# A change to a kernel

A Trainium2 kernel in raw Bass. Each change is traced through the code before it is run; then its result is given, and at the end why.

## The inputs

From the reference program:

~~~python
D_MODEL = 2048
BATCH = 1
SEQ = 256
DEPTH = 1
N_META = 16
CONV_CH = D_MODEL
CONV_WIDTH = 31
GLA_HEADS = 4
GLA_DK = D_MODEL // 2 // GLA_HEADS
GLA_DV = D_MODEL // GLA_HEADS
GLA_GATE_RANK = 16
GLA_TAU = 16.0
GLA_CHUNK = 64
PEER_HEADS = 8
PEER_NKEYS = 128
PEER_N = PEER_NKEYS * PEER_NKEYS
PEER_DK = 256
PEER_TOPK = 16
PEER_TOKEN_BLOCK = 128
EPS = 1e-6
COL_CONV = 2 * CONV_CH
COL_Q = GLA_HEADS * GLA_DK
COL_K = GLA_HEADS * GLA_DK
COL_V = GLA_HEADS * GLA_DV
COL_R = GLA_HEADS * GLA_DV
COL_A = GLA_GATE_RANK
COL_MERGE = 2 * D_MODEL
COL_TOTAL = COL_CONV + COL_Q + COL_K + COL_V + COL_R + COL_A + COL_MERGE
N_MEM = 256
N_MIXERS = 2
EXPAND = 2
INNER = EXPAND * D_MODEL
XA_HEADS = 4
XA_WIDTH = INNER // 4
XA_DIM = XA_WIDTH // XA_HEADS
MIX_WIDTH = INNER - XA_WIDTH
DN_HEAD_DIM = 128
DN_V_HEADS = MIX_WIDTH // DN_HEAD_DIM
DN_QK_HEADS = DN_V_HEADS // 2
DN_QK_WIDTH = DN_QK_HEADS * DN_HEAD_DIM
DN_CONV = 4
DN_CHUNK = 64
SB_HEAD_DIM = 128
SB_BLOCK = 128
def setup_inputs(seed=0):
    out = dict(first_inputs(seed))
    for name, value in second_inputs(seed + 1).items():
        if name != "x":
            out[name + "_2"] = value
    return out
def setup_inputs(seed=0):
    import zlib
    import numpy as np
    out = dict(_drawn_inputs(seed))
    spreads = {}
    factors = {'conv_ln_g': 2.966,
     'conv_ln_b': 3.087,
     'gla_norm_g': 3.449,
     'norm_g_2': 3.802,
     'mem_norm_g_2': 8.0,
     'xa_q_norm_g_2': 8.0,
     'xa_k_norm_g_2': 8.0,
     'dn_out_norm_g_2': 6.136}
    for name, (base, spread) in spreads.items():
        noise = np.random.default_rng([zlib.crc32(name.encode()), seed]).standard_normal(out[name].shape)
        drawn = base * np.exp(spread * noise) if base else spread * noise
        out[name] = __import__('jax').numpy.asarray(drawn.astype(out[name].dtype))
    for name, factor in factors.items():
        out[name] = (out[name] * factor).astype(out[name].dtype)
    return out
~~~

## The kernel

This version passes the check below. Parts that the changes do not touch are left out, as marked.

~~~python
import itertools
import math
from contextlib import ExitStack, contextmanager
import concourse.bass as bass
from concourse import mybir
F32 = mybir.dt.float32
U32 = mybir.dt.uint32
ALU = mybir.AluOpType
ACT = mybir.ActivationFunctionType
AX = mybir.AxisListType
ds = bass.ds
P = 128
D = 2048
KT = D // P
TX = 256
NM = 16
T = NM + TX
MT = TX // P
EPS = 1e-6
PW = 256
RING = 4
TPP = PW // P
BANKS = 8
BANK = 512
# ... lines 25 to 27 left out
GH, GDK, GDV, GRANK = 4, 256, 512, 16
# ... lines 29 to 32 left out
C_A = C_R + GH * GDV
C_MERGE = C_A + GRANK
QKT = GH * GDK // P
GC = 128
GTAU = 16.0
GSUB = 16
PH, NKEY, PTOP = 8, 128, 16
# ... lines 40 to 44 left out
CQKV = 2 * KH * DH + VH * DH
C_AB = CQKV
C_XQ = CQKV + 2 * VH
# ... lines 48 to 51 left out
INNER = 2 * D
# ... lines 53 to 56 left out
                     ("gla_norm_g", 16), ("norm2_g", 16)):
    PAR[_name] = (0, _at, _rows)
    _at += _rows
_at = 0
for _name, _rows in (("mem_norm_g_2", 16), ("norm_g_2", 16), ("xa_q_norm_g_2", 2), ("xa_k_norm_g_2", 2),
# ... lines 62 to 67 stand in the diff
    def sem(name):
        handle = nc.alloc_semaphore(name=name)
        scopes[-1].append(handle)
        return handle
    @contextmanager
    def phase():
        with ExitStack() as c:
            scopes.append([])
# ... lines 76 to 85 left out
    with outer:
        def tensor(name, shape, dt=F32):
            return outer.enter_context(nc.sbuf_tensor(name, shape, dt))
        PS = outer.enter_context(nc.psum_tensor("PS", [P, BANKS, BANK], F32))
        ring = tensor("ring", [P, RING, KT, PW])
# ... lines 91 to 103 left out
        slot_loaded = [sem(f"slot_loaded{s}") for s in range(RING)]
        tile_ready = sem("tile_ready")
        def load_turn(sp, source, i, g0):
            for s in range(RING):
                sp.wait_ge(tile_ready, TPP * (g0 + s + 1) + i * TPI)
                sp.dma_start(ring[:, s, :, :], source(s, i)).then_inc(slot_loaded[s], 16)
        def panels(w, first):
            return lambda s, i: w[first + s + i * RING]
        wout_panel, wq_panel = panels(a["w_out"], 0), panels(a["peer_wq"], 0)
        G_WO, G_WQ, G_DN = 0, 8, 16
        WQ_END = TPI + TPP * G_DN
        def spot(at, *shape):
            return shaped(mem[:, at:at + math.prod(shape)], shape)
        def ring_spot(at, *shape):
# ... lines 118 to 135 stand in the diff
        rT, bT, S = spot(16896, KT, TX), spot(20992, NT, T), spot(23168, NT, GDV)
        kd, qe, qs = spot(27264, NT, GC), spot(28288, NT, GC), spot(29312, NT, GC)
        kdt, vt, o_tok = spot(30336, NT, P), spot(31360, GH, GDV), spot(33408, GH, GDV)
        ref, dec = spot(35456, NT, NSUB), spot(35520, NT, 1)
        ssn, rsn = spot(35528, GH), spot(35532, 2, GH)
        h_tok, mem_tok = spot(0, MT, D), spot(16640, MT, D)
        keyT, grow = spot(31488, 2 * PH, P), spot(33536, D)
        x_in, m_in, k_in, g_in = (sem(n) for n in ("x_in", "mem_in", "keys_in", "norm2_in"))
        xtok, sq, cw = spot(16896, MT, D), spot(4096, D), spot(7168, CONV_W * KT)
        metaT, metaQ, scale_of = spot(20992, KT, NM), spot(21248, KT, NM), spot(21504, T)
        by_row, meta_sum = spot(21776, MT, P), spot(22032, NM)
        gate, hp, acc = spot(16896, 4, T), spot(17984, 4, HPAD + T), spot(19128, 4, TX)
        sums, ls, sqb = spot(20152, 2, TX), spot(23168, NT, T), spot(23168, KT, TX)
        wa2, wal = mem[0:GRANK, 31360:32384], spot(32384, KT, GRANK)
        alT, keep = mem[0:GRANK, 32640:32640 + T], spot(32912, T)
        kdm, ss = spot(33408, NT, NM), spot(35540, 3, MT)
        gm, prod = spot(30336, 4, TX), spot(20992, 4, TX)
        TRI = NT // 2 * GSUB * NSUB * (NSUB + 1) // 2
        ks_f = [ring_spot(10240 + half * TRI, TRI) for half in range(2)]
        attS, vm = ring_spot(10240 + 2 * TRI, GH, GC), ring_spot(10752 + 2 * TRI, KT, NM)
        caus, stat = ring_spot(11008 + 2 * TRI, GC), ring_spot(11136 + 2 * TRI, 2, TX)
        assert 11136 + 2 * TRI + 2 * TX <= 4 * 4096
        mu, rstd = stat[:, 0, :], stat[:, 1, :]
        def ks(half, sub):
            w = (sub + 1) * GSUB
# ... lines 161 to 166 stand in the diff
            (meta_in, x0_in, x1_in, xt_in, par_in, tap_in, wal_in, id_done, consts, masks, sq_done, sq_dve, rt_done, rs_done,
             by_row_ready, meta_sums, rows_done, scale_ready, xs_done, tile_fin,
# ... lines 169 to 175 stand in the diff
                "z_ready", "z_out", "lg", "z_chain", "b_ready", "diffs", "exps", "muls", "kq_out", "v_out", "r_out",
# ... lines 177 to 183 stand in the diff
                def _(sp):
                    sp.dma_start(metaT, a["meta_turned"]).then_inc(meta_in, 16)
                    sp.dma_start(par[:, :, :], a["params"][:, 0:2, :]).then_inc(par_in, 16)
                    sp.dma_start(xtok[:, 0, :], a["x"][0, 0:P, :]).then_inc(x0_in, 16)
                    sp.dma_start(xtok[:, 1, :], a["x"][0, P:2 * P, :]).then_inc(x1_in, 16)
                    sp.dma_start(xT, a["tokens_turned"]).then_inc(xt_in, 16)
# ... lines 190 to 203 stand in the diff
                            for m in range(MT):
                                sp.dma_start(mem_tok[:, m, :], a["mem_2"][0, m * P:(m + 1) * P, :]).then_inc(m_in, 16)
# ... lines 206 to 212 stand in the diff
                def _(pool):
                    nc.gpsimd.memset(ones[:, :], 1.0).then_inc(id_done, 1)
                    nc.gpsimd.memset(eps_c[:, :], EPS).then_inc(id_done, 1)
                    pool.wait_ge(id_done, 2)
                    nc.gpsimd.affine_select(out=ident[:, :], in_=ones[:, :], compare_op=ALU.is_equal, fill=0.0,
# ... lines 218 to 224 left out
                    nc.gpsimd.memset(keep[:, NM:T].rearrange("p (c n) -> p c n", n=GC)[:, :, 0:1], 0.0).then_inc(consts, 1)
# ... lines 226 to 228 left out
                    for k in range(KT):
                        pool.wait_ge(taps_done, conv_done(k))
                        if k == 0:
                            nc.gpsimd.tensor_copy(sums[:, 0, :], conv_y[:, 0, :]).then_inc(lsum, 1)
                        else:
                            pool.wait_ge(lsum, k)
                            nc.gpsimd.tensor_tensor(sums[:, 0, :], sums[:, 0, :], conv_y[:, k, :], ALU.add).then_inc(lsum, 1)
                    pool.wait_ge(squared, 1)
                    for k in range(1, KT):
                        if k > 1:
# ... lines 239 to 244 stand in the diff
                    def bank_free(n):
                        kind, t = first[n]
                        if kind == "a":
                            pe.wait_ge(glu, t + 1)
                        elif kind == "b":
                            pe.wait_ge(gate_ready, t + 1)
                        elif kind == "k":
                            pe.wait_ge(kq_out, t + 1)
                        elif kind == "q":
                            pe.wait_ge(kq_out, NT + t + 1)
                        elif kind == "v":
                            pe.wait_ge(v_out, 2 * t + 2)
                        elif kind == "r":
                            pe.wait_ge(r_out, t + 1)
                        elif kind == "m":
                            pe.wait_ge(m_out, t + 1)
                        elif kind == "y":
                            pe.wait_ge(y_out, t + 1)
                        elif kind == "g":
                            pe.wait_ge(m_out, KT + t + 1)
                        else:
                            pe.wait_ge(o_mul, t + 1)
                    def stream(upto):
                        for n in range(at[0], upto):
                            kind, t = first[n]
                            pe.wait_ge(ft_in[slot_of[n]], 16 * (nth_in[n] + 1))
                            if n >= 4:
                                bank_free(n - 4)
                            if t == 0 and kind == "y":
                                pe.wait_ge(conv_act, KT)
                            if t == 0 and kind == "o":
                                pe.wait_ge(ot_out, MT * KT)
                            wide = kind in "abkv"
                            for k in range(KT):
                                if n == 0:
                                    pe.wait_ge(xs_done, k + 1)
                                if wide:
                                    x = xT[:, k, :]
                                elif kind == "y":
                                    x = conv_y[:, k, :]
                                elif kind == "o":
# ... lines 286 to 295 stand in the diff
                            last = nc.tensor.matmul(PS[0:GRANK, 0, 0:T], wal[:, k, :], xT[:, k, :], start=(k == 0),
                                                    stop=(k == KT - 1))
                        last.then_inc(al_ready, 1)
                    def decays(half):
# ... lines 300 to 303 left out
                        for t in range(4 * half, 4 * half + 4):
                            nc.tensor.matmul(PS[:, t % 4, 0:T], wa2[:, t * P:(t + 1) * P], alT, start=True,
# ... lines 306 to 326 left out
                    def state_products(n, half, L):
                        if half == 0:
                            pe.wait_ge(vt_out, n + 1)
                            pe.wait_ge(kt_out, n + 1)
                            if n:
                                pe.wait_ge(o_out, GH)
# ... lines 333 to 336 left out
                        last.then_inc(s_done, 1)
# ... lines 338 to 349 left out
                    def outputs(n):
# ... lines 351 to 354 left out
                        else:
                            pe.wait_ge(ot_out, KT)
# ... lines 357 to 360 left out
                        last.then_inc(o_done, 1)
                    def out_transposes(n):
                        pe.wait_ge(o_out, GH * (n + 1))
# ... lines 364 to 368 left out
                        last.then_inc(ot_done, 1)
# ... lines 370 to 372 left out
                    nc.tensor.matmul(PS[:, 0, 0:NM], ones[:, :], meta_sum, start=True, stop=True).then_inc(meta_sums, 1)
# ... lines 374 to 385 left out
                    pe.wait_ge(z_out, NT)
# ... lines 387 to 412 left out
                    stream(76)
                    state_products(1, 1, GC)
                    stream(77)
                    v_transposes(2, lambda e: vT[:, e, GC:2 * GC], GC)
                    stream(78)
                    scores(1, 0)
                    stream(79)
                    scores(1, 1)
                    stream(82)
                    out_transposes(0)
                    stream(84)
# ... lines 424 to 430 stand in the diff
                    def evict_to(upto):
                        for n in range(at[0], upto):
                            kind, t = first[n]
                            src = PS[:, 4 + n % 4, :]
                            if kind not in "yo":
                                act.wait_ge(tile_fin, n + 1)
                            if kind == "k":
                                nc.scalar.activation(kq[:, t, :], src[:, 0:T], ACT.Copy).then_inc(kq_out, 1)
                            elif kind == "q":
                                nc.scalar.activation(kq[:, NT + t, NM:T], src[:, 0:TX], ACT.Copy).then_inc(kq_out, 1)
                            elif kind == "v":
                                nc.scalar.activation(vm[:, t, :], src[:, 0:NM], ACT.Copy).then_inc(v_out, 1)
# ... lines 443 to 460 stand in the diff
                        act.wait_ge(kt_done, n + 1)
                        nc.scalar.activation(kdt[0:L, :, :], PS[0:L, 0:2, :].rearrange("p b (t n) -> p (b t) n", n=P),
                                             ACT.Copy).then_inc(kt_out, 1)
                    def vt_evict(n, L):
                        act.wait_ge(vt_done, n + 1)
                        nc.scalar.activation(vt[0:L, :, :], PS[0:L, 0:4, :], ACT.Copy).then_inc(vt_out, 1)
                    def o_norm(n):
                        act.wait_ge(o_done, n + 1)
                        if n:
                            act.wait_ge(ot_done, n)
                        for h in range(GH):
                            nc.scalar.activation(o_tok[:, h, :], PS[:, h, :], ACT.Square, accum_out=ssn[:, h:h + 1]).then_inc(o_squares, 1)
                        act.wait_ge(o_squares, GH * (n + 1))
                        nc.scalar.activation(rsn[:, 0, :], ssn, ACT.Sqrt, bias=eps_c[:, :], scale=1.0 / GDV).then_inc(o_roots, 1)
                    def o_evict(n):
                        act.wait_ge(o_inv, n + 1)
                        for h in range(GH):
                            nc.scalar.activation(o_tok[:, h, :], PS[:, h, :], ACT.Copy, scale=rsn[:, 1, h:h + 1]).then_inc(o_out, 1)
# ... lines 479 to 481 left out
                    nc.scalar.activation(scale_of[:, 0:NM], PS[:, 0, 0:NM], ACT.Sqrt, bias=eps_c[:, :], scale=1.0 / D).then_inc(rt_done, 1)
# ... lines 483 to 486 left out
                    nc.scalar.activation(ss[:, 1, :], ss[:, 0, :], ACT.Sqrt, bias=eps_c[:, :], scale=1.0 / D).then_inc(rt_done, 1)
                    act.wait_ge(rows_done, 1)
                    nc.scalar.activation(scale_of[:, NM:T], PS[:, 1, 0:TX], ACT.Copy).then_inc(scale_ready, 1)
                    for j in range(KT):
                        act.wait_ge(tile_fin, 2 * j + 2)
                        if j >= 4:
                            act.wait_ge(glu, j - 3)
                        nc.scalar.activation(gate[:, j % 4, :], PS[:, 4 + (2 * j + 1) % 4, 0:T], ACT.Sigmoid).then_inc(gate_ready, 1)
                    act.wait_ge(al_ready, 1)
                    nc.scalar.activation(alT, PS[0:GRANK, 0, 0:T], ACT.Copy).then_inc(al_out, 1)
# ... lines 497 to 503 left out
                    act.wait_ge(z_out, NT)
# ... lines 505 to 520 left out
                    nc.scalar.activation(sqb, conv_y, ACT.Square).then_inc(squared, 1)
                    evict_to(52)
                    act.wait_ge(var_done, 1)
                    nc.scalar.activation(rstd, PS[:, 1, 0:TX], ACT.Sqrt, bias=eps_c[:, :], scale=1.0 / D).then_inc(root, 1)
                    evict_to(54)
                    act.wait_ge(normed, 1)
                    for k in range(KT):
                        nc.scalar.activation(conv_y[:, k, :], conv_y[:, k, :], ACT.Silu, bias=pcol("conv_ln_b", k),
                                             scale=pcol("conv_ln_g", k)).then_inc(conv_act, 1)
# ... lines 530 to 536 left out
                    act.wait_ge(s_done, 2)
# ... lines 538 to 540 left out
                    evict_to(74)
# ... lines 542 to 546 left out
                    fade(ks_f[1], ks_f[1], exps)
                    fade(qe, bT[:, :, NM + GC:T], exps)
                    evict_to(77)
                    act.wait_ge(s_done, 4)
                    vt_evict(2, GC)
# ... lines 552 to 558 stand in the diff
                    def evict_to(upto):
                        for n in range(at[0], upto):
                            kind, t = first[n]
                            src = PS[:, 4 + n % 4, 0:TX]
                            if kind == "y":
# ... lines 564 to 578 stand in the diff
                            dve.wait_ge(taps_done, conv_done(j - 4))
                        nc.vector.tensor_tensor(hp[:, j % 4, HPAD:], PS[:, 4 + 2 * j % 4, 0:T], gate[:, j % 4, :],
                                                ALU.mult).then_inc(glu, 1)
                    def chunk_diffs(n):
                        t0 = NM + n * GC
# ... lines 584 to 587 left out
                        dve.wait_ge(zchain, 2 + NT + n)
                        for sub in range(NSUB):
                            w = (sub + 1) * GSUB
                            r = ref[:, :, sub:sub + 1]
                            for half in range(2):
                                tt = slice(NT // 2 * half, NT // 2 * (half + 1))
                                nc.vector.tensor_tensor(ks(half, sub), r[:, tt, :].broadcast_to([P, NT // 2, w]), b[:, tt, 0:w],
                                                        ALU.subtract).then_inc(diffs, 1)
# ... lines 596 to 609 left out
                    def mask(n, half):
# ... lines 611 to 613 left out
                        if n and half == 0:
                            dve.wait_ge(o_done, 1)
                        for sub in range(NSUB):
                            w = (sub + 1) * GSUB
                            cols = slice(sub * GSUB, w)
# ... lines 619 to 622 left out
                    def o_inverse(n):
                        dve.wait_ge(o_roots, n + 1)
                        nc.vector.reciprocal(rsn[:, 1, :], rsn[:, 0, :]).then_inc(o_inv, 1)
                    def state(n, half):
                        dve.wait_ge(s_done, 2 * n + half + 1)
# ... lines 628 to 634 left out
                    def out_evict(n):
                        dve.wait_ge(ot_done, n + 1)
                        if n == 0:
                            dve.wait_ge(r_out, KT)
                        for e in range(KT):
                            cols = slice(n * GC, (n + 1) * GC)
                            nc.vector.scalar_tensor_tensor(oT[:, e, cols], PS[:, e // 4, (e % 4) * P:(e % 4 + 1) * P],
                                                           pcol("gla_norm_g", e), rT[:, e, cols], ALU.mult, ALU.mult).then_inc(ot_out, 1)
# ... lines 643 to 645 left out
                    nc.vector.tensor_reduce(meta_sum, metaQ.rearrange("p k n -> p n k"), axis=AX.X, op=ALU.add).then_inc(sq_dve, 1)
# ... lines 647 to 651 left out
                    nc.vector.reciprocal(scale_of[:, 0:NM], scale_of[:, 0:NM]).then_inc(rs_done, 1)
# ... lines 653 to 662 left out
                    for k in range(KT):
                        nc.vector.scalar_tensor_tensor(xT[:, k, :], xT[:, k, :], pcol("norm1_g", k), scale_of, ALU.mult,
                                                       ALU.mult).then_inc(xs_done, 1)
# ... lines 666 to 672 left out
                    for g in range(KT // 2):
                        dve.wait_ge(glu, 2 * g + 2)
                        for tap in range(CONV_W):
                            for j in (2 * g, 2 * g + 1):
                                src = hp[:, j % 4, tap:tap + TX]
# ... lines 678 to 691 left out
                    nc.vector.scalar_tensor_tensor(bT, bT, 0.0, ls, ALU.min, ALU.subtract).then_inc(zchain, 1)
                    dve.wait_ge(zchain, 1)
                    for t in range(NT):
                        nc.vector.tensor_tensor_scan(bT[:, t, :], keep, bT[:, t, :], 0.0, ALU.mult, ALU.add).then_inc(zchain, 1)
                    dve.wait_ge(zchain, 1 + NT)
                    nc.vector.tensor_tensor(kdm, bT[:, :, NM - 1:NM].broadcast_to([P, NT, NM]), bT[:, :, 0:NM],
                                            ALU.subtract).then_inc(diffs, 1)
                    nc.vector.tensor_tensor(kd, bT[:, :, NM + GC - 1:NM + GC].broadcast_to([P, NT, GC]), bT[:, :, NM:NM + GC],
                                            ALU.subtract).then_inc(diffs, 1)
                    chunk_diffs(0)
                    dve.wait_ge(mean_done, 1)
                    nc.vector.tensor_scalar(mu, PS[:, 0, 0:TX], 1.0 / D, None, ALU.mult).then_inc(mu_ready, 1)
                    dve.wait_ge(mu_ready, 1)
                    nc.vector.tensor_tensor(conv_y, conv_y, mu.unsqueeze(1).broadcast_to([P, KT, TX]), ALU.subtract).then_inc(centred, 1)
                    dve.wait_ge(exps, 7)
                    dve.wait_ge(kq_out, 2 * NT)
                    nc.vector.tensor_tensor(kdm, kdm, kq[:, 0:NT, 0:NM], ALU.mult).then_inc(muls, 1)
                    nc.vector.tensor_tensor(kd, kd, kq[:, 0:NT, NM:NM + GC], ALU.mult).then_inc(muls, 1)
# ... lines 710 to 717 left out
                    nc.vector.tensor_tensor(conv_y, conv_y, rstd.unsqueeze(1).broadcast_to([P, KT, TX]), ALU.mult).then_inc(normed, 1)
# ... lines 719 to 734 left out
                    mask(1, 1)
                    evict_to(82)
                    out_evict(0)
                    evict_to(84)
# ... lines 739 to 745 stand in the diff
        CG, GU, KU, UT, BANKS_U, PG, PB = D - CD, D - CU, CU // P, 4, 4, 4, 3
        W0, W1 = ring_spot(0, NKEY // LO, P, LO), spot(4096, NKEY // LO, P, LO)
        weights_of = (W0, W1)
        Ug = spot(20736, US, GU)
# ... lines 750 to 753 left out
        sq_tok, memT = spot(20736, MT, D), spot(4096, KT, TX)
# ... lines 755 to 761 left out
        NKV, KVB, MPS = 8, (3, 5), KU // 2
# ... lines 763 to 769 left out
        first, second = spot(34560, OS, NKEY), spot(34560 + OS * NKEY, OS, NKEY)
# ... lines 771 to 778 left out
        kx_dram = nc.dram_tensor("memory_keys", (P, XH * XD // P, TX), F32).ap()
        vx_dram = nc.dram_tensor("memory_values", (P, MT, XH * XD), F32).ap()
        mem_dram = nc.dram_tensor("memory_turned", (P, KT, TX), F32).ap()
        pick_dram = nc.dram_tensor("second_keys", (MT, P, P), F32).ap()
        kx_in, vx_in = sem("memory_keys_in"), sem("memory_values_in")
# ... lines 784 to 805 left out
        wt_in = [sem(f"wt_in{s}") for s in range(WS)]
        ab_in = sem("wab_in")
# ... lines 808 to 836 left out
        with phase() as c:
            (f_in, h_added, h_squares, ht_done, ht_out, m_squares, m_roots,
# ... lines 839 to 844 left out
             nt_out, pool_step, dve_step, pe_step) = (sem("p_" + n) for n in (
# ... lines 846 to 858 left out
            u_in = [sem(f"u_in{s}") for s in range(US)]
            vg_in = [sem(f"vg_in{s}") for s in range(GS)]
# ... lines 861 to 864 left out
            with nc.Block() as block:
                @block.sync
                def _(sp):
# ... lines 868 to 892 left out
                    def kv_out(p):
                        sp.wait_ge(kv_taken, 2 * (p + 1))
                        to = kx_dram[:, 2 * p:2 * p + 2, :] if p < NKV // 2 else vx_dram[:, :, (p - NKV // 2) * PW:(p - NKV // 2 + 1) * PW]
# ... lines 896 to 981 left out
                def _(pe):
# ... lines 983 to 1113 left out
                    def dense(i, m):
# ... lines 1115 to 1118 left out
                        for at in range(0, CD, BANK):
                            w = min(BANK, CD - at)
                            to = PS[:, 2 * m + at // BANK, :] if w == BANK else PS[:, 4 + m, 0:w]
# ... lines 1122 to 1328 left out
                def _(dve):
# ... lines 1330 to 1352 left out
                    def search(n):
                        m, h = divmod(n, PH)
                        src = score_t(n).rearrange("p (s k) -> p s k", s=2)
# ... lines 1356 to 1561 left out
        tiles = [("x", 48 + t, 48 + t) for t in range(8)]
# ... lines 1563 to 1576 left out
        before = [{kind: sum(1 for x in tiles[:n] if x[0] == kind) for kind in "xcz"} for n in range(NTILE + 1)]
# ... lines 1578 to 1634 left out
        def pair(x):
            return x.unsqueeze(2).broadcast_to([P, QG, VG // QG, P])
# ... lines 1637 to 1647 left out
        with phase() as c:
# ... lines 1649 to 1663 left out
            with nc.Block() as block:
# ... lines 1665 to 1729 left out
                def _(pe):
# ... lines 1731 to 1822 left out
                    for i in range(NG):
# ... lines 1824 to 1837 left out
                        for l in range(LEV):
                            for m in range(MT):
# ... lines 1840 to 1844 left out
                                for h in range(VG):
                                    to = PS[:, m, h * P:(h + 1) * P]
# ... lines 1847 to 1918 left out
                    ks = [list(range(KT)), [k for k in range(KT) if k not in late] + late]
# ... lines 1920 to 2108 left out
                def _(dve):
                    at = [0]
                    def evict(n):
                        kind, wt, dst = tiles[n]
                        had = before[n][kind]
                        if kind == "c":
                            src, to = bank_of(n), dacc[:, had % 4, :]
# ... lines 2116 to 2194 left out
                    for i in range(NG):
# ... lines 2196 to 2199 left out
                        else:
                            dve.wait_ge(o_done, 2 * i)
                        rows = decay[:, i % 2, :, :]
                        dve.wait_ge(decay_in[i % 2], 16 * (i // 2 + 1))
                        for m in range(MT):
                            nc.vector.tensor_tensor(dT[:, m, :, :], rows[:, :, m * P:(m + 1) * P], cast4(colg(0, m, i)),
                                                    ALU.subtract).then_inc(d_ready, 1)
                            dve.wait_ge(d_ready, i * 5 + (2 * m + 1))
                            nc.vector.scalar_tensor_tensor(dT[:, m, :, :], dT[:, m, :, :], 0.0,
                                                           mneg.unsqueeze(1).broadcast_to([P, VG, P]), ALU.min,
                                                           ALU.add).then_inc(d_ready, 1)
                        nc.vector.tensor_tensor(kdl[:, :, :], rows[:, :, P - 1:P], colg(0, 0, i), ALU.subtract).then_inc(d_ready, 1)
# ... lines 2212 to 2224 left out
                        for m in range(MT):
                            dve.wait_ge(p_done, i * (LEV * MT) + (m + 1))
                            nc.vector.tensor_tensor(YT[:, m, :, :], idb, No[:, m, :, :], ALU.subtract).then_inc(fixed, 1)
                            dve.wait_ge(p_out, i * (LEV * MT) + (m + 1))
                            nc.vector.tensor_tensor(Y[:, m, :, :], idb, Pb[:, m, :, :], ALU.subtract).then_inc(y_out, 1)
# ... lines 2230 to 2238 left out
                        for l in range(1, LEV):
                            for m in range(MT):
# ... lines 2241 to 2247 left out
                                ins.then_inc(y_out, 1)
# ... lines 2249 to 2261 left out
                        nc.vector.tensor_tensor(vt[:, 1, :, :], vt[:, 1, :, :], u[:, 1, :, :], ALU.subtract).then_inc(r_ready, 1)
# ... lines 2263 to 2270 left out
                    for i in range(4):
                        for cg in range(2):
                            for m in range(MT):
                                dve.wait_ge(tile_ready, WQ_END + i * TPI + 4 * cg + 2 + m + 1)
                                xc = x1[:, m, i * 2 * PW + cg * PW:i * 2 * PW + (cg + 1) * PW]
                                nc.vector.tensor_tensor(xc, xc, PS[:, cg * MT + m, 0:PW], ALU.add).then_inc(o2_taken, 1)
# ... lines 2277 to 2281 left out
def kernel(**inputs):
# ... lines 2283 to 2297 left out
    given["peer_keys"] = np.concatenate([given.pop(name)[0].transpose(2, 0, 1) for name in ("peer_k1", "peer_k2")], axis=1)
    dn, w2 = given.pop("dn_w_in_2")[0], given.pop("w_out_2")[0]
    peer_v = given.pop("peer_v")[0]
    w_in, w_co, w_go = (given.pop(name)[0] for name in ("w_in", "w_conv_out", "w_gla_out"))
# ... lines 2302 to 2310 stand in the diff
    for name, (t, at, rows) in PAR.items():
        par[:, t, at:at + rows] = (given[name] if name == "norm2_g" else given.pop(name)).reshape(rows, P).T
    given["params"] = par
    given["conv_taps"] = given.pop("conv_w")[0].reshape(CONV_W * KT, P).T
    given["dn_taps"] = given.pop("dn_conv_w_2")[0].reshape(-1, P).T
# ... lines 2316 to 2319 left out
    wide = np.concatenate([dn[:, 0:CQKV], dn[:, C_XQ:]], axis=1)
    given["dn_tiles"] = wide.reshape(KT, P, -1, P).transpose(2, 1, 0, 3)
# ... lines 2322 to 2333 left out
~~~

## The check

Each version is built for the chip and then run in the instruction-level simulator with its race detector on. The run must end, and the outputs must be finite and agree with the reference within bounds. A version can fail by a data race, a semaphore race, a deadlock, NaN or inf, wrong values, a read of memory that it has not written, or a refusal by the build. The simulator fills memory that was never written with NaN and refuses most reads of bytes that still belong to an earlier tile.

## Change 1, to the kernel above

~~~diff
--- before.py
+++ after.py
@@ -62,6 +62,14 @@
                      ("dn_out_norm_g_2", 1)):
     PAR[_name] = (1, _at, _rows)
     _at += _rows
+def first_order():
+    tiles = [x for j in range(KT) for x in (("a", j), ("b", j))]
+    tiles += [("k", t) for t in range(QKT)] + [("q", t) for t in range(QKT)]
+    tiles += [("v", t) for t in range(KT)] + [("r", t) for t in range(KT)]
+    tiles += [x for t in range(4) for x in (("m", t), ("y", t))]
+    tiles += [(kind, t + j) for t in range(4, KT, 2) for kind in "my" for j in range(2)]
+    tiles += [(kind, t + j) for t in range(0, KT, 2) for kind in "go" for j in range(2)]
+    return tiles
 def build(nc, a, out):
     outer = ExitStack()
     scopes = [[]]
@@ -118,18 +126,22 @@
             return shaped(ring_f[:, at:at + math.prod(shape)], shape)
         ring_f = ring[:, :, :, :].rearrange("p s k n -> p (s k n)")
         NT, NSUB = 2 * GH, GC // GSUB
-        FS = 5
-        first = [x for j in range(KT) for x in (("a", j), ("b", j))]
-        first += [("k", t) for t in range(NT)] + [("q", t) for t in range(NT)]
-        first += [("v", t) for t in range(KT)] + [("r", t) for t in range(KT)]
-        first += [x for t in range(KT) for x in (("m", t), ("y", t))]
-        first += [x for t in range(KT) for x in (("g", t), ("o", t))]
+        FS = 6
+        first = first_order()
         NF = len(first)
-        LATE = NF - 9
-        slot_of = [n % FS if n < LATE else 2 + (n - LATE) % 3 for n in range(NF)]
+        N0, KH2 = 88, KT // 2
+        NPAIRS = (NF - N0) // 2
+        LATE = NF - 8
+        slot_of = [n % 5 if n < N0 else (3 + n - N0) % FS if n < LATE else (3, 4, 5, 2)[(n - LATE) % 4] for n in range(NF)]
         nth_in = [slot_of[:n].count(slot_of[n]) for n in range(NF)]
         last_in = [max([j for j in range(n) if slot_of[j] == slot_of[n]], default=-1) for n in range(NF)]
-        wslot = ring_spot(0, FS, KT, P)
+        FREE01 = max(n for n in range(NF) if slot_of[n] < 2) + 1
+        wslots = [ring_spot(2048 * s if s < 5 else 13312, KT, P) for s in range(FS)]
+        tsum = ring_spot(10240, 3, KH2, P)
+        pair_out = ring_spot(15360, 2, 4, P)
+        pair_u = [spot(20736 + 512 * s, 4, P) for s in range(2)]
+        sum_x = [spot(23168 + 1024 * i, KH2, P) for i in range(4)]
+        sum_y = [spot(at, KH2, P) for at in (27264, 28288, 22016, 29312)]
         conv_y, oT, xT = spot(0, KT, TX), spot(4096, KT, TX), spot(8192, KT, T)
         vT, mixT = oT, spot(12544, KT, TX)
         kq = spot(12544, 2 * NT, T)
@@ -161,6 +173,12 @@
             at = NT // 2 * GSUB * sub * (sub + 1) // 2
             return ks_f[half][:, at:at + NT // 2 * w].rearrange("p (t n) -> p t n", n=w)
         TAPS = 2 * CONV_W
+        Y_END = first.index(("y", KT - 1)) + 1
+        def quarter(kind, m, k):
+            ks = slice(k * KH2, (k + 1) * KH2)
+            if kind in "mg":
+                return xT[:, ks, NM + m * P:NM + (m + 1) * P]
+            return (conv_y if kind == "y" else oT)[:, ks, m * P:(m + 1) * P]
         def conv_done(j):
             return TAPS * (j // 2) + TAPS - 1 + j % 2
         with phase() as c:
@@ -169,7 +187,7 @@
              gate_ready, glu, taps_done, pad_done, al_ready, al_out, z_ready, z_out, lg, zchain, b_ready, diffs, exps, muls,
              kq_out, v_out, r_out, m_out, y_out, o_mul, o_add, lsum, mean_done, mu_ready, centred, squared, qsum, var_done,
              root, rstd_ready, normed, conv_act, kt_done, kt_out, vt_done, vt_out, s_done, s_out, att_done, att_out, o_done,
-             o_squares, o_roots, o_inv, o_out, ot_done, ot_out) = (sem("f_" + n) for n in (
+             o_squares, o_roots, o_inv, o_out, ot_done, ot_out, s_made, t_made, product_fin, first_out, paired) = (sem("f_" + n) for n in (
                 "meta_in", "x0_in", "x1_in", "xT_in", "par_in", "tap_in", "wal_in", "id_done", "consts", "masks", "sq_done", "sq_dve",
                 "rt_done", "rs_done", "by_row", "meta_sums", "rows_done", "scale_ready", "xT_scaled",
                 "tile_fin", "gate_ready", "glu", "taps_done", "pad_done", "al_ready", "al_out",
@@ -177,7 +195,7 @@
                 "m_out", "y_out", "o_mul", "o_add", "lsum", "mean_done", "mu_ready", "centred", "squared", "qsum", "var_done", "root",
                 "rstd_ready", "conv_normed", "conv_act", "k_transposed", "kdt_out", "v_transposed", "vt_out", "state_done",
                 "state_out", "att_done", "att_out", "go_done", "go_squares", "go_roots", "go_inverse", "go_out",
-                "o_transposed", "oT_out"))
+                "o_transposed", "oT_out", "operand_sums", "weight_sums", "product_fin", "first_product_out", "paired"))
             ft_in = [sem(f"ft_in{s}") for s in range(FS)]
             with nc.Block() as block:
                 @block.sync
@@ -190,14 +208,16 @@
                     for n in range(NF):
                         if last_in[n] >= 0:
                             sp.wait_ge(tile_fin, last_in[n] + 1)
-                        sp.dma_start(wslot[:, slot_of[n], :, :], a["first_tiles"][n]).then_inc(ft_in[slot_of[n]], 16)
+                        if slot_of[n] == 5 and nth_in[n] == 0:
+                            sp.wait_ge(o_done, 2)
+                        sp.dma_start(wslots[slot_of[n]], a["first_tiles"][n]).then_inc(ft_in[slot_of[n]], 16)
                         if n == 1:
                             sp.dma_start(cw, a["conv_taps"]).then_inc(tap_in, 16)
                             sp.dma_start(dcw[:, :], a["dn_taps"]).then_inc(tap_in, 16)
                             sp.dma_start(wal, a["w_alow"]).then_inc(wal_in, 16)
                             sp.dma_start(wa2, a["w_alpha2"][0]).then_inc(wal_in, 16)
-                        if n == LATE - 3:
-                            sp.wait_ge(tile_fin, first.index(("y", KT - 1)) + 1)
+                        if n == NF - 12:
+                            sp.wait_ge(tile_fin, Y_END)
                             for m in range(MT):
                                 sp.dma_start(h_tok[:, m, :], a["x"][0, m * P:(m + 1) * P, :]).then_inc(x_in, 16)
                             sp.wait_ge(ot_out, MT * KT)
@@ -206,7 +226,7 @@
                             sp.dma_start(keyT, a["peer_keys"]).then_inc(k_in, 16)
                             sp.dma_start(grow, a["norm2_g"][0:1, :].broadcast_to([P, D])).then_inc(g_in, 16)
                     for s in range(RING):
-                        sp.wait_ge(tile_fin, LATE - 3 if s == 0 else NF)
+                        sp.wait_ge(tile_fin, FREE01 if s == 0 else NF)
                         sp.dma_start(ring[:, s, :, :], wout_panel(s, 0)).then_inc(slot_loaded[s], 16)
                     sp.wait_ge(tap_in, 32)
                 @block.gpsimd
@@ -239,6 +259,21 @@
                             pool.wait_ge(qsum, k - 1)
                         nc.gpsimd.tensor_tensor(sums[:, 1, :], sqb[:, 0, :] if k == 1 else sums[:, 1, :], sqb[:, k, :],
                                                 ALU.add).then_inc(qsum, 1)
+                    def operand_sums(i, kind, s):
+                        nc.gpsimd.tensor_tensor(s[0], quarter(kind, 1, 0), quarter(kind, 1, 1), ALU.add).then_inc(s_made, 1)
+                        nc.gpsimd.tensor_tensor(s[2], quarter(kind, 0, 0), quarter(kind, 1, 0), ALU.subtract).then_inc(s_made, 1)
+                        pool.wait_ge(s_made, 4 * i + 1)
+                        nc.gpsimd.tensor_tensor(s[1], s[0], quarter(kind, 0, 0), ALU.subtract).then_inc(s_made, 1)
+                        pool.wait_ge(s_made, 4 * i + 3)
+                        nc.gpsimd.tensor_tensor(s[3], quarter(kind, 0, 1), s[1], ALU.subtract).then_inc(s_made, 1)
+                    pool.wait_ge(o_done, 2)
+                    pool.wait_ge(xs_done, KT)
+                    operand_sums(0, "m", sum_x)
+                    pool.wait_ge(conv_act, KT)
+                    operand_sums(1, "y", sum_y)
+                    pool.wait_ge(tile_fin, Y_END)
+                    pool.wait_ge(ot_out, MT * KT)
+                    operand_sums(2, "o", sum_y)
                 @block.tensor
                 def _(pe):
                     at = [0]
@@ -286,10 +321,40 @@
                                     x = oT[:, k, :]
                                 else:
                                     x = xT[:, k, NM:T]
-                                last = nc.tensor.matmul(PS[:, 4 + n % 4, 0:T if wide else TX], wslot[:, slot_of[n], k, :], x,
+                                last = nc.tensor.matmul(PS[:, 4 + n % 4, 0:T if wide else TX], wslots[slot_of[n]][:, k, :], x,
                                                         start=(k == 0), stop=(k == KT - 1))
                             last.then_inc(tile_fin, 1)
                         at[0] = upto
+                    def product(bank, at, w, x):
+                        for k in range(KH2):
+                            last = nc.tensor.matmul(PS[:, bank, at * P:(at + 1) * P], w[:, k, :], x[:, k, :], start=(k == 0),
+                                                    stop=(k == KH2 - 1))
+                        return last
+                    def pair(q):
+                        n = N0 + 2 * q
+                        kind, t = first[n]
+                        b0, b1 = 2 * (q % 4), 2 * (q % 4) + 1
+                        wa, wb = wslots[slot_of[n]], wslots[slot_of[n + 1]]
+                        s = sum_x if kind in "mg" else sum_y
+                        pe.wait_ge(ft_in[slot_of[n]], 16 * (nth_in[n] + 1))
+                        if q >= 4:
+                            pe.wait_ge(paired, 4 * (q - 3))
+                        elif q == 0:
+                            pe.wait_ge(ot_out, MT * KT)
+                        elif q >= 2:
+                            bank_free(N0 - 8 + 2 * q)
+                            bank_free(N0 - 7 + 2 * q)
+                        product(b0, 0, wa[:, 0:KH2, :], quarter(kind, 0, 0))
+                        pe.wait_ge(t_made, 4 * q + 2)
+                        pe.wait_ge(s_made, 4 if kind in "mg" else 8 if kind == "y" else 12)
+                        product(b0, 2, wb[:, 0:KH2, :], s[2])
+                        product(b0, 3, tsum[:, 0, :, :], s[0]).then_inc(product_fin, 1)
+                        pe.wait_ge(t_made, 4 * q + 3)
+                        product(b0, 1, tsum[:, 1, :, :], s[1]).then_inc(product_fin, 1)
+                        pe.wait_ge(t_made, 4 * q + 4)
+                        product(b1, 1, tsum[:, 2, :, :], quarter(kind, 1, 1)).then_inc(product_fin, 1)
+                        product(b1, 0, wa[:, KH2:KT, :], quarter(kind, 0, 1)).then_inc(tile_fin, 1)
+                        product(b1, 2, wb[:, KH2:KT, :], s[3]).then_inc(tile_fin, 1)
                     def low_rank():
                         pe.wait_ge(wal_in, 32)
                         for k in range(KT):
@@ -424,7 +489,9 @@
                     outputs(1)
                     stream(86)
                     out_transposes(1)
-                    stream(NF)
+                    stream(N0)
+                    for q in range(NPAIRS):
+                        pair(q)
                 @block.scalar
                 def _(act):
                     at = [2 * KT]
@@ -443,18 +510,22 @@
                                 nc.scalar.activation(vT[:, t, :], src[:, NM:T], ACT.Copy).then_inc(v_out, 1)
                             elif kind == "r":
                                 nc.scalar.activation(rT[:, t, :], src[:, 0:TX], ACT.Silu).then_inc(r_out, 1)
-                            elif kind in "mg":
-                                if kind == "m":
-                                    if t == 0:
-                                        act.wait_ge(s_done, 4)
-                                    elif t >= 4:
-                                        act.wait_ge(y_out, t - 3)
-                                elif t < 4:
-                                    act.wait_ge(y_out, KT - 3 + t)
-                                else:
-                                    act.wait_ge(o_mul, t - 3)
+                            elif kind == "m":
+                                if t == 0:
+                                    act.wait_ge(s_done, 4)
                                 nc.scalar.activation(gm[:, t % 4, :], src[:, 0:TX], ACT.Sigmoid).then_inc(m_out, 1)
                         at[0] = max(upto, at[0])
+                    def pair_gate(q):
+                        kind, t = first[N0 + 2 * q]
+                        act.wait_ge(paired, 4 * (q + 1))
+                        if kind == "m":
+                            act.wait_ge(y_out, t - 2)
+                        elif t < 4:
+                            act.wait_ge(y_out, KT - 2 + t)
+                        else:
+                            act.wait_ge(o_mul, t - 2)
+                        nc.scalar.activation(gm[:, t % 4:t % 4 + 2, :], pair_out[:, 0, :, :].rearrange("p (a b) n -> p a (b n)", b=MT),
+                                             ACT.Sigmoid).then_inc(m_out, 2)
                     def fade(x, src, by):
                         nc.scalar.activation(x, src, ACT.Exp, scale=1.0 / GTAU).then_inc(by, 1)
                     def kt_evict(n, L):
@@ -552,7 +623,14 @@
                     evict_to(84)
                     o_norm(1)
                     o_evict(1)
-                    evict_to(NF)
+                    evict_to(N0)
+                    for q in range(NPAIRS):
+                        act.wait_ge(product_fin, 3 * q + 2)
+                        if q >= 2:
+                            act.wait_ge(paired, 4 * (q - 1))
+                        nc.scalar.activation(pair_u[q % 2][:, 0, :], PS[:, 2 * (q % 4), 0:P], ACT.Copy).then_inc(first_out, 1)
+                        if q % 2 == 0:
+                            pair_gate(q)
                 @block.vector
                 def _(dve):
                     at = [0]
@@ -564,15 +642,53 @@
                                 dve.wait_ge(tile_fin, n + 1)
                                 dve.wait_ge(m_out, t + 1)
                                 nc.vector.tensor_tensor(mixT[:, t, :], src, gm[:, t % 4, :], ALU.mult).then_inc(y_out, 1)
-                            elif kind == "o":
-                                dve.wait_ge(tile_fin, n + 1)
-                                dve.wait_ge(m_out, KT + t + 1)
-                                if t >= 4:
-                                    dve.wait_ge(o_add, t - 3)
-                                nc.vector.tensor_tensor(prod[:, t % 4, :], src, gm[:, t % 4, :], ALU.mult).then_inc(o_mul, 1)
-                                dve.wait_ge(o_mul, t + 1)
-                                nc.vector.tensor_tensor(mixT[:, t, :], mixT[:, t, :], prod[:, t % 4, :], ALU.add).then_inc(o_add, 1)
                         at[0] = max(upto, at[0])
+                    def weight_sums(q):
+                        n = N0 + 2 * q
+                        wa, wb = wslots[slot_of[n]], wslots[slot_of[n + 1]]
+                        dve.wait_ge(ft_in[slot_of[n]], 16 * (nth_in[n] + 1))
+                        dve.wait_ge(ft_in[slot_of[n + 1]], 16 * (nth_in[n + 1] + 1))
+                        if q:
+                            dve.wait_ge(product_fin, 3 * q - 2)
+                        nc.vector.tensor_tensor(tsum[:, 0, :, :], wb[:, 0:KH2, :], wa[:, 0:KH2, :], ALU.subtract).then_inc(t_made, 1)
+                        nc.vector.tensor_tensor(wb[:, 0:KH2, :], wb[:, KH2:KT, :], wb[:, 0:KH2, :], ALU.subtract).then_inc(t_made, 1)
+                        if q:
+                            dve.wait_ge(product_fin, 3 * q - 1)
+                        dve.wait_ge(t_made, 4 * q + 1)
+                        nc.vector.tensor_tensor(tsum[:, 1, :, :], wb[:, KH2:KT, :], tsum[:, 0, :, :], ALU.subtract).then_inc(t_made, 1)
+                        if q:
+                            dve.wait_ge(product_fin, 3 * q)
+                        dve.wait_ge(t_made, 4 * q + 3)
+                        nc.vector.tensor_tensor(tsum[:, 2, :, :], wa[:, KH2:KT, :], tsum[:, 1, :, :], ALU.subtract).then_inc(t_made, 1)
+                    def pair_evict(q):
+                        n = N0 + 2 * q
+                        kind, t = first[n]
+                        x = PS[:, 2 * (q % 4), :].rearrange("p (i n) -> p i n", n=P)
+                        y = PS[:, 2 * (q % 4) + 1, :].rearrange("p (i n) -> p i n", n=P)
+                        to, u = pair_out[:, q % 2, :, :], pair_u[q % 2]
+                        dve.wait_ge(tile_fin, n + 2)
+                        if kind == "m" and t > 4 or kind == "g":
+                            dve.wait_ge(m_out, t if kind == "m" else KT + t)
+                        dve.wait_ge(first_out, q + 1)
+                        nc.vector.tensor_tensor(u[:, 3, :], x[:, 1, :], u[:, 0, :], ALU.add).then_inc(paired, 1)
+                        dve.wait_ge(paired, 4 * q + 1)
+                        nc.vector.tensor_tensor(u[:, 1:3, :], x[:, 2:4, :], u[:, 3:4, :].broadcast_to([P, 2, P]), ALU.add).then_inc(paired, 1)
+                        dve.wait_ge(paired, 4 * q + 2)
+                        nc.vector.tensor_tensor(to[:, 0:3, :], y[:, 0:3, :], u[:, 0:3, :], ALU.add).then_inc(paired, 1)
+                        nc.vector.tensor_tensor(to[:, 3, :], x[:, 3, :], u[:, 1, :], ALU.add).then_inc(paired, 1)
+                    def pair_mix(q):
+                        kind, t = first[N0 + 2 * q]
+                        to = pair_out[:, q % 2, :, :].rearrange("p (a b) n -> p a (b n)", b=MT)
+                        mix, by = mixT[:, t:t + 2, :], gm[:, t % 4:t % 4 + 2, :]
+                        dve.wait_ge(paired, 4 * (q + 1))
+                        if kind == "y":
+                            dve.wait_ge(m_out, t + 2)
+                            nc.vector.tensor_tensor(mix, to, by, ALU.mult).then_inc(y_out, 2)
+                        else:
+                            dve.wait_ge(m_out, KT + t + 2)
+                            nc.vector.tensor_tensor(to, to, by, ALU.mult).then_inc(o_mul, 2)
+                            dve.wait_ge(o_mul, t + 2)
+                            nc.vector.tensor_tensor(mix, mix, to, ALU.add).then_inc(o_add, 2)
                     def gated(j):
                         dve.wait_ge(gate_ready, j + 1)
                         if j >= 4:
@@ -739,7 +855,14 @@
                     o_inverse(1)
                     evict_to(86)
                     out_evict(1)
-                    evict_to(NF)
+                    weight_sums(0)
+                    evict_to(N0)
+                    for q in range(NPAIRS):
+                        if q + 1 < NPAIRS:
+                            weight_sums(q + 1)
+                        pair_evict(q)
+                        if q % 2:
+                            pair_mix(q)
         def flat(t):
             return t.rearrange("p k n -> p (k n)")
         HN, US, GS, VS, OS, LO = MT * PH, 4, 4, 4, 4, 16
@@ -2302,9 +2425,10 @@
     cols = [w_in[:, at + j * P:at + (j + 1) * P] for j in range(KT) for at in (0, D)]
     cols += [w_in[:, at + j * P:at + (j + 1) * P] for at in (C_K, C_Q) for j in range(GH * GDK // P)]
     cols += [w_in[:, at + j * P:at + (j + 1) * P] for at in (C_V, C_R) for j in range(KT)]
-    for at, w in ((C_MERGE, w_co), (C_MERGE + D, w_go)):
-        for j in range(KT):
-            cols += [w_in[:, at + j * P:at + (j + 1) * P], w[:, j * P:(j + 1) * P]]
+    at_of = {"m": (w_in, C_MERGE), "g": (w_in, C_MERGE + D), "y": (w_co, 0), "o": (w_go, 0)}
+    for kind, j in first_order()[len(cols):]:
+        w, at = at_of[kind]
+        cols.append(w[:, at + j * P:at + (j + 1) * P])
     given["first_tiles"] = np.stack([x.reshape(KT, P, P).transpose(1, 0, 2) for x in cols])
     given["w_alow"] = w_in[:, C_A:C_MERGE].reshape(KT, P, GRANK).transpose(1, 0, 2)
     par = np.zeros((P, 2, P), np.float32)
~~~

### Trace

1. Diff, hunk by hunk.
 - `first_order()`: new tile order; m/y and g/o come in pairs from tile 88.
 - Layout: `FS = 6`, `slot_of`, `wslots`, `tsum`, `pair_out` in the ring; `pair_u`, `sum_x`, `sum_y` in `mem`.
 - `Y_END`, `quarter`: operand blocks.
 - Semaphores `s_made, t_made, product_fin, first_out, paired`.
 - SP: slot-5 gate on `o_done`, `h_tok` load moved to `n == NF - 12`, ring slot 0 gated by `FREE01`.
 - Pool: `operand_sums`.
 - PE: `product`, `pair`, all eight banks.
 - ACT: `evict_to` cut, `pair_gate`, copies into `pair_u`.
 - DVE: `weight_sums`, `pair_evict`, `pair_mix`.
 - Host: columns follow `first_order`.

2. Counts. 32 + 16 + 32 + 8 = 88 = N0; 24 + 32 more give NF = 144, NPAIRS = 28, LATE = 136, Y_END = 112. Tile 88 takes slot 3 (last tile 83), 89 slot 4 (84), 90 slot 5 (fresh), 91 slot 0 (85), 135 slot 2. Late tiles: 136→3, 137→4, 138→5, 139→2. The host loop starts at `len(cols)` = 80, which is ("m", 0), so tiles and columns agree. The five new semaphore names stand in the same order on both sides.

3. Is the seven-product algebra right? With wa0, wa1, wb0, wb1 as weight halves, tsum0 = wb0−wa0, wb0 becomes wb1−wb0, tsum1 = wb1−tsum0, tsum2 = wa1−tsum1. On the tokens, s0 = X10+X11 (token half, K half), s2 = X00−X10, s1 = s0−X00, s3 = X01−s1. `u[3]` = P1+P6, `u[1]` adds P7, `u[2]` adds P5; `to[0]` = P1+P2, `to[1]` takes the negated P4, `to[2]` adds P3, `to[3]` = P5+`u[1]`. That is Winograd's form, ordered tile-major then token half, as `"p (a b) n -> p a (b n)"` expects. Values are sound.

4. PSUM. Do readers meet PE writes in a bank? All four products of b0 precede the increment to 3q+2, and ACT reads b0 after `product_fin` 3q+2, while PE moves to b1. DVE waits `tile_fin` n+2 and `first_out` q+1, so ACT has left b0. PE reuses banks after `paired` 4(q−3), the end of pair q−4. At the start, q = 0 waits `ot_out` 32, and q = 2, 3 wait `bank_free` of tiles 84 to 87, which hold banks 4 to 7. Each group in a bank ends before the next `start`; the Trainium skill's PSUM page says a first matmul clears bits and not data, so earlier products survive.

5. Slots. A reload waits `tile_fin` of the slot's last tile. For wa the final read is the wa1 product (n+1), for wb the s3 product (n+2); DVE reads precede these through `t_made` 4q+4. FREE01 = 135 is tile 134, the wa of pair 23, finished at count 135. Slot 5 (ring 13312..15360) lies over `ks_f[1]` and `attS`, and `sp.wait_ge(o_done, 2)` follows `outputs(1)`, the last consumer of `attS`, which comes after `scores(1, 1)`, the last reader of `ks_f[1]`, in the sequence visible here.

6. `tsum` reuse. Pair q rewrites tsum0 after `product_fin` 3q−2, tsum1 after 3q−1, tsum2 after 3q: exactly the three counts of pair q−1 that mark their reads. The in-place wb0 write touches a freshly loaded tile. PE reads it after `t_made` 4q+2.

7. `mem` areas. `sum_x` 23168..27264 replaces S, `sum_y` replaces kd, qe, part of bT (22016..23040) and qs, all after `o_done` 2. `pair_u` 20736..21760 covers the end of rT and part of bT; its first write follows pair 0's products, hence `ot_out` 32. `mem_tok` ends at 20736, just below. `sum_y` is rewritten for "o" after `tile_fin` 112, when the y products are over. `h_tok` overwrites `conv_y` after 112 too; Pool's reads precede via `s_made` 8.

8. Gate handshakes. `gm` at t = 8 needs `y_out` 6, freeing tiles 4 and 5; g at 0 needs 14; g at 4 needs `o_mul` 2. `pair_out[:, 0]` is rewritten after `m_out` t or KT + t, the previous gate. `pair_u[q % 2]` waits `paired` 4(q−1). Deadlock? `weight_sums(q+1)` before `pair_evict(q)` needs only PE's pair q, which needs `paired` 4(q−3); tiles 140/141 need `tile_fin` 137/138, from pair 24, itself free to run. No cycle appears.

9. Who releases `pair_out` at the end? It is `ring_spot(15360, 2, 4, P)`, ring elements 15360..16384 per partition. A ring slot holds KT·PW = 4096 elements, so `ring[:, 3]` is 12288..16384 and contains all of `pair_out`. SP runs `sp.wait_ge(tile_fin, FREE01 if s == 0 else NF)` and then `sp.dma_start(ring[:, s, :, :], wout_panel(s, 0))`, with nothing else between.

10. Last pair, q = 27, n = 142. PE's last product raises `tile_fin` to 144. DVE's `pair_evict(27)` waits `dve.wait_ge(tile_fin, n + 2)`, which is the same 144, and only then writes `to[:, 0:3, :]` and `to[:, 3, :]` in `pair_out[:, 1]` (15872..16384). `pair_mix(27)` afterwards reads it, multiplies in place and reads it again into `mixT`. SP passes on the same event and writes those bytes with the panel for slot 3.

11. Can another SP wait order it? The last tile load, 143, waits `tile_fin` 140; the block at n = 132 waits 112 and `ot_out`. No SP wait here is on `paired`, `o_mul`, `o_add` or `m_out`. `pair_gate(26)`'s ACT read of `pair_out[:, 0]` waits `paired` 108 and is likewise unordered with the DMA. The three preceding DMA issues give no order: in that loop SP waits only on `tile_fin`. Before the change, `prod` sat in `mem` and ring slot 3 held just weights and dead scratch at that point, so `tile_fin` NF was sufficient; now it is not.

12. Other parts of slots 1 to 3 at 144: wslots 2 to 5 and `tsum` have had their last PE reads, and the last DVE writes of `tsum` preceded them through `t_made` 112. Only `pair_out` is exposed.

13. Weighing: arithmetic, banks, slots and semaphore counts close. The DMA into `ring[:, 3]` against DVE's write and read of `pair_out` in pair 27 is unordered on every schedule, since both sides start from `tile_fin` 144. Wrong values could follow, but the race detector should report the conflict first. The forecast is a data race at the end of this block.

Verdict before the run: it fails with a data race (chance of passing: 4 in 100).

### Result

The version failed with a data race.

~~~text
RaceCondition: Single-core race (core 0)
WRITE(ring) without proper synchronization with prior op READ(ring) which is Activation instruction #194, but this WRITE is only synchronized with Activation instructions through #192. The current op is SDMA packets on HWDGE queue of SP (qSPDynamicHW) engines 0,1,2,3,4,5,6,7,8,9,10,11,12,13,14,15 (#162 on engine 0).
Prior Instruction I-4538 : ACT Activation out=[dt.float32@mem_set+30848:[[35584, 128], [1, 512]]] in=[dt.float32@ring_set+15360:[[16384, 128], [1, 512]], 0, 1, 0] func=ActivationFunctionType.Sigmoid  update:S[f_m_out]+=2
Current Instruction I-359 :  SP DMACopy wait:S[f_tile_fin]>=144 out=[dt.float32@ring_set+12288:[[16384, 128], [1, 4096]]] in=[dt.float32@in_w_out_set+1572864:[[4096, 128], [1, 4096]]] queue=qSPDynamicHW mode=Copy oob_is_err=True cce_op=AluOpType.bypass single_packet=False ant_dge_precooked=True  update:S[slot_loaded3]+=16
~~~

## Trying a fix

Steps 9 to 11 found it: I-359 loads ring 12288..16384 after `tile_fin` 144, while I-4538, `pair_gate(26)`, reads 15360..15872. Slot 3 must also wait for `pair_mix(27)`, whose last `o_add` covers both halves of `pair_out`, since it follows the gate's `m_out` 32.

~~~diff
--- before.py
+++ after.py
@@ -228,4 +228,6 @@
                     for s in range(RING):
                         sp.wait_ge(tile_fin, FREE01 if s == 0 else NF)
+                        if s == RING - 1:
+                            sp.wait_ge(o_add, KT)
                         sp.dma_start(ring[:, s, :, :], wout_panel(s, 0)).then_inc(slot_loaded[s], 16)
                     sp.wait_ge(tap_in, 32)
~~~

Eight g/o mixes add 2 each, so `o_add` ends at 16, which is `KT`. The last add reads `pair_out[:, 1]` and follows the waits on both gate and evictions, so ACT and DVE are both done before the load. No earlier work needs slot 3's panel, so no cycle appears. The remaining risk is a fault in left-out code or in a later phase that this race hid. Chance of passing: 88 in 100.

The patched version passed the check.

The run confirms that one wait on `o_add` closes the reported race and that no deadlock or second fault shows in the simulator; the patched version was not run on a chip. The patch cures the fault: 16 is reached only by the final add of pair 27. It gives up the overlap of slot 3's panel load with the last evictions and mix; slots 0 to 2 load as before. No other printed place needs mending.

## Why change 1 failed

The rule comes from the message: a DMA write issued by SP needs a semaphore chain or a barrier from every earlier read or write of its bytes on a compute engine. A matmul count such as `tile_fin` marks when products reach PSUM, not when other engines have finished with results copied into the buffer. Before the change ACT read the gate's matmul result straight from PSUM and the gated products went to `prod` in `mem`, both outside the ring. In the code nothing orders the two accesses on a chip either; the panel could overwrite values still unread.

The trace in hindsight. The forecast was right. Steps 9 to 11 decided it. Step 11 named the reported pair of accesses; step 13 put DVE's pair 27 accesses first, also unordered but not what the message prints.

One false part is in step 11: "ring slot 3 held just weights and dead scratch". The old `wslot` ended at 5 × 2048 = 10240, below 12288, so slot 3 held no weights. Step 1 also says that the `h_tok` load moved: the old `LATE - 3` and the new `NF - 12` are both 132, so it stays at the same place in the load loop.

The patched version adds only the `o_add` wait and passes, which bears out in the simulator the algebra, bank, slot and handshake checks of steps 3 to 8. Steps 5 and 7 leaned on left-out lines for the last uses of the older scratch.

To carry over. When a change moves results of a later stage into a buffer that a DMA refills, check that the refill is ordered, directly or through a chain of waits, after the last access to those results on every engine, not only after the matmuls that precede them.
